# A change to a kernel

A Trainium2 kernel in raw Bass. Each change is traced through the code before it is run; then its result is given, and at the end why.

## The inputs

From the reference program:

~~~python
D_MODEL = 1024
BATCH = 1
SEQ = 512
DEPTH = 1
DEC_BATCH = 1
DEC_SEQ = 512
PAST_LEN = 128
GRID_W = 64
QBLK = 128
D_PLE = 256
EPS = 1e-6
H_A = 4
DH_A = 64
W_A = H_A * 2 * DH_A
H_B = 8
KV_B = 2
REP_B = H_B // KV_B
DH_B = 64
W_B = H_B * DH_B
ROPE_THETA = 10000.0
H_C = 8
DH_C = 64
W_C = H_C * DH_C
NA_ROWS = 8
NA_COLS = 16
T5_BUCKETS = 32
T5_MAX_DIST = 128
IN_SIZES = (
    2 * H_A * DH_A, 2 * H_A * DH_A, W_A, W_A,
    W_B, KV_B * DH_B, KV_B * DH_B, W_B,
    W_C, W_C, W_C, W_C,
    3 * D_MODEL,
)
IN_W = sum(IN_SIZES)
kernel_name = "hybrid_diff_gqa_natten_encoder"
_drawn_inputs = setup_inputs
def setup_inputs(seed: int = 0) -> dict:
    key = jax.random.key(seed)
    ks = jax.random.split(key, 20)
    f32 = jnp.float32
    def nrm(k, shape, scale):
        return jax.random.normal(k, shape, f32) * scale
    return {
        "x_prompt": nrm(ks[0], (BATCH, SEQ, D_MODEL), 1.0),
        "x_sample": nrm(ks[1], (DEC_BATCH, DEC_SEQ, D_MODEL), 1.0),
        "p_prompt": nrm(ks[2], (DEPTH, BATCH, SEQ, D_PLE), 1.0),
        "p_sample": nrm(ks[3], (DEPTH, DEC_BATCH, DEC_SEQ, D_PLE), 1.0),
        "t5_table": nrm(ks[4], (T5_BUCKETS, 2 * H_A), 0.2),
        "pre_norm_g": 1.0 + nrm(ks[5], (DEPTH, D_MODEL), 0.1),
        "w_in": nrm(ks[6], (DEPTH, D_MODEL, IN_W), D_MODEL ** -0.5),
        "lambda_qk": nrm(ks[7], (DEPTH, 4, DH_A), 0.1),
        "subln_g": 1.0 + nrm(ks[8], (DEPTH, 2 * DH_A), 0.1),
        "q_norm_g": 1.0 + nrm(ks[9], (DEPTH, DH_B), 0.1),
        "k_norm_g": 1.0 + nrm(ks[10], (DEPTH, DH_B), 0.1),
        "na_rpb": nrm(ks[11], (DEPTH, H_C, 2 * NA_ROWS - 1, 2 * NA_COLS - 1), 0.2),
        "w_branch_a": nrm(ks[12], (DEPTH, W_A, D_MODEL), W_A ** -0.5),
        "w_branch_b": nrm(ks[13], (DEPTH, W_B, D_MODEL), W_B ** -0.5),
        "w_branch_c": nrm(ks[14], (DEPTH, W_C, D_MODEL), W_C ** -0.5),
        "w_out": nrm(ks[15], (DEPTH, D_MODEL, D_MODEL), D_MODEL ** -0.5),
        "post_norm_g": 1.0 + nrm(ks[16], (DEPTH, D_MODEL), 0.1),
        "w_ple_proj": nrm(ks[17], (DEPTH, D_PLE, D_MODEL), D_PLE ** -0.5),
        "w_ple_gate": nrm(ks[18], (DEPTH, D_MODEL, D_MODEL), D_MODEL ** -0.5),
    }
def setup_inputs(seed=0):
    import zlib
    import numpy as np
    out = dict(_drawn_inputs(seed))
    spreads = {}
    factors = {'q_norm_g': 8.0, 'k_norm_g': 8.0, 'na_rpb': 3.795}
    for name, (base, spread) in spreads.items():
        noise = np.random.default_rng([zlib.crc32(name.encode()), seed]).standard_normal(out[name].shape)
        drawn = base * np.exp(spread * noise) if base else spread * noise
        out[name] = __import__('jax').numpy.asarray(drawn.astype(out[name].dtype))
    for name, factor in factors.items():
        out[name] = (out[name] * factor).astype(out[name].dtype)
    return out
~~~

## The kernel

This version passes the check below. Parts that the changes do not touch are left out, as marked.

~~~python
import concourse.bass as bass
from concourse import mybir
from contextlib import ExitStack
F32 = mybir.dt.float32
F32R = mybir.dt.float32r
ALU = mybir.AluOpType
ACT = mybir.ActivationFunctionType
AX = mybir.AxisListType
P = 128
D = 1024
KC = D // P
TOK = 1024
TILES = TOK // P
GROUPS = 2
SEQ = TOK // GROUPS
QT = SEQ // P
GRID_W = 64
ROWS = SEQ // GRID_W
CB = P // ROWS
HD = 64
UNITS = 4
D_PLE = 256
T5 = 32
REL = 2 * SEQ - 1
ZW = 16 * 6 + 64 * 7 + 16
WIN = (ROWS - 1) * GRID_W + 48
NBIAS = 7 * P
# ... lines 28 to 31 left out
LEAD = 8
# ... lines 33 to 35 left out
C_KEYS = [(0, 2), (0, 3), (1, 4), (2, 4)]
C_BIAS = [0, 2 * P, 2 * P, 5 * P]
N_A = 0
N_KQV = 16
N_MERGE = [19, 42, 74]
# ... lines 41 to 49 stand in the diff
    with ExitStack() as ctx:
        def sb(name, shape, dt=F32):
            return ctx.enter_context(nc.sbuf_tensor(name, shape, dt))
        def sem(name):
            return ctx.enter_context(nc.semaphore(name))
        h_hi = sb("h_hi", [P, KC, TOK], F32R)
        h_lo = sb("h_lo", [P, KC, TOK], F32R)
# ... lines 57 to 64 left out
        vg = sb("vg", [P, TOK])
# ... lines 66 to 68 left out
        tables = sb("tables", [P, 2 * NBIAS + ZW])
        w_hi = sb("w_hi", [P, 2, TOK], F32R)
        w_lo = sb("w_lo", [P, 2, TOK], F32R)
        stage = sb("stage", [P, 2, TOK])
# ... lines 73 to 76 left out
        ps = ctx.enter_context(nc.psum_tensor("ps", [P, 8, 512], F32))
        bias = tables[:, 0:2 * NBIAS].rearrange("p (e n) -> p e n", e=2)
# ... lines 79 to 84 stand in the diff
        ones2 = small[:, 4:6]
        lam_sum = small[:, 6:8]
        lam_exp = small[:, 8:10]
        x_ss = small[:, 16:24]
        x_rstd = small[:, 24:32]
# ... lines 90 to 92 left out
        const_in = sem("const_in")
        x_in = [sem(f"x_in{i}") for i in range(4)]
        lam_summed = sem("lambda_summed")
        lam_exped = sem("lambda_exp")
        ones_ready = sem("ones_ready")
        f_turned = sem("t5_bias_in_psum")
        f_saved = sem("t5_bias_in_sbuf")
        f_stored = sem("t5_bias_in_dram")
        raw_in = sem("raw_bias_in")
        raw_used = sem("raw_bias_spread")
        bias_ready = sem("bias_ready")
        w_in_slot = [sem("stage0_in"), sem("stage1_in")]
        w_hi_done = sem("w_hi_done")
        w_ready = sem("w_split")
        block_done = sem("block_done")
        x_sq = sem("x_squared")
        x_var = sem("x_variance")
        x_pow = sem("x_rstd_ready")
        x_scaled = sem("x_scaled")
        x_turned = sem("x_turned")
        h_hi_done = sem("h_hi_done")
        h_ready = sem("h_split")
        q_hi_done = sem("q_hi_done")
        q_ready = sem("q_split")
        k_hi_done = sem("k_hi_done")
        k_ready = sem("k_split")
        plain = sem("plain_saved")
        turned = sem("plain_turned")
        v_hi_done = sem("v_hi_done")
        v_ready = sem("v_split")
# ... lines 123 to 132 left out
        maxed = sem("max_ready")
# ... lines 134 to 144 left out
        y_ready = sem("y_written")
# ... lines 146 to 153 left out
        y_split = sem("y_split")
        mg_tanh = sem("merge_tanh_done")
        merged = sem("merged")
# ... lines 157 to 159 left out
        pool_entered = sem("gpsimd_entered")
        g_in = sem("post_gain_in")
# ... lines 162 to 167 stand in the diff
        r_pow = sem("out_rstd")
        x2_ready = sem("x2_ready")
        x2_copied = sem("x2_copied")
        x2_turned = sem("x2_turned")
# ... lines 172 to 181 left out
        banks = lambda b: ps[:, b:b + 2, :].rearrange("p b n -> p (b n)")
        flat = lambda t: t[:, :, :].rearrange("p a n -> p (a n)")
        x_row = lambda t: m[:, t, :, :].rearrange("p k q -> p (k q)")
        y_row = lambda i: y[:, bass.ds(i, 1), :].rearrange("p a n -> p (a n)")
        s_row = lambda slot: s[:, slot, :, :].rearrange("p e n -> p (e n)")
        m_tile = lambda t: m[:, bass.ds(t, 1), :, :].rearrange("p t k q -> p (t k q)")
        flat4 = lambda t: t[:, :, :, :].rearrange("p a b n -> p (a b n)")
        y_hi, y_lo = flat4(pt_hi), flat4(pt_lo)
        lhs = [(q_hi, q_lo), (k_hi, k_lo)]
        pg_parts = [(y_hi, y_lo), (h_hi[:, 0:4, :].rearrange("p a n -> p (a n)"), h_lo[:, 0:4, :].rearrange("p a n -> p (a n)"))]
        p_hi, p_lo = flat(v_hi), flat(v_lo)
# ... lines 193 to 198 stand in the diff
        RAW_ROW = [2 * NBIAS + ZW, P]
        def skewed(base, first, dims):
            return bass.AP(tensor=base.tensor, offset=base.offset + first, ap=dims)
# ... lines 202 to 205 left out
        def turned_probs(pt, j, near, both):
            g, qt = divmod(j, QT)
            lo, hi = C_KEYS[qt] if near else (0, QT)
            cols = slice(qt * P, (qt + 1) * P)
# ... lines 210 to 220 left out
            def loop(self, i, per):
                self.start, self.per = self.base + self.n, per
                self.base, self.n = self.start + i * per, 0
            def leave(self, iterations):
                assert self.n == self.per, (self.n, self.per)
                self.base, self.n = self.start + iterations * self.per, 0
        block = ctx.enter_context(nc.Block())
        @block.sync
        def _(sp):
            def load_w(n, slot, src):
                sp.wait_ge(w_ready, LEAD + n - 1)
                sp.dma_start(stage[:, slot, 0:src.shape[-1]], src).then_inc(w_in_slot[slot], 16)
            def one(blocks, i):
                return blocks[bass.ds(i, 1)].rearrange("a p n -> (a p) n")
# ... lines 235 to 244 left out
            def load_rope(gain, swapped):
                sp.dma_start(rope_tab[:, 0:512], rope_cos).then_inc(rope_in, 16)
                sp.dma_start(rope_tab[:, 512:1024], rope_sin).then_inc(rope_in, 16)
                sp.dma_start(rope_tab[:, 1024:1152], gain.broadcast_to([P, P])).then_inc(rope_in, 16)
                sp.dma_start(rope_tab[:, 1152:1280], swapped.broadcast_to([P, P])).then_inc(rope_in, 16)
# ... lines 250 to 279 stand in the diff
                load_w(N_MERGE[0] + f, (N_MERGE[0] + f) % 2, w_gates[f])
            sp.wait_ge(roped, LEAD + 1)
            load_rope(q_g, q_g_swapped)
            load_merge_rest(0)
            with sp.Fori(0, UNITS - 1) as i:
# ... lines 285 to 289 left out
            with sp.Fori(0, UNITS) as i:
                for slot in range(4):
                    load_w(N_C + 4 * i + slot, slot % 2, one(w_qkvg_c, 4 * i + slot))
                    if slot % 2 == 1:
                        half = slot // 2
                        sp.wait_ge(rope_turned, LEAD + UNITS + 1)
                        sp.wait_ge(raw_used, LEAD + 8 + 2 * i + half)
                        row = rpb[bass.ds(2 * i + half, 1), :]
                        sp.dma_start(raw[:, 0:WIN], skewed(row, 0, [[GRID_W, ROWS], [1, CB], [1, WIN]])) \
# ... lines 299 to 308 stand in the diff
            sp.dma_start(p_raw, p_feat).then_inc(p_in, 16)
            for c in range(2):
                load_w(N_PG[0] + c, c, w_pg[c])
            with sp.Fori(1, TILES // 2) as i:
                for c in range(2):
                    load_w(N_PG[0] + 2 * i + c, c, one(w_pg, 2 * i + c))
                    sp.wait_ge(x2_ready, LEAD + 2 * i + c - 1)
                    sp.dma_start(y[:, c, :], one(x_tok, 2 * i + c)).then_inc(xr_in[c], 16)
# ... lines 317 to 336 left out
        def _(pool):
            steps = Steps(pool_step)
            def inv_sqrt(dst, src, signal):
                n = src.shape[-1]
                nc.gpsimd.tensor_tensor(dst, src, neg_half.broadcast_to([P, n]), ALU.pow).then_inc(signal, 1)
# ... lines 342 to 349 stand in the diff
                hi = w_hi[:, slot, 0:width] if hi is None else hi
                nc.gpsimd.tensor_tensor(dst, stage[:, slot, 0:width], f32(hi), ALU.subtract).then_inc(w_ready, 1)
            def split_merge(b, chunks):
                n, slot = N_MERGE[b], N_MERGE[b] % 2
                with pool.Fori(chunks.start, chunks.stop) as f:
# ... lines 355 to 357 left out
            with pool.Fori(0, UNITS) as i:
                split_w(N_A + 4 * i + 1, 1)
                pool.wait_ge(maxed, LEAD + 8 * i)
                for part in range(2):
                    pool.wait_ge(raw_in, 32 * i + 16 * part + 16)
# ... lines 363 to 400 left out
            with pool.Fori(0, UNITS) as i:
                split_w(N_C + 4 * i + 1, 1)
                pool.wait_ge(maxed, LEAD + 8 * (2 * UNITS + i))
                for half in range(2):
                    pool.wait_ge(raw_in, 16 * 8 + 32 * i + 16 * half + 16)
                    first = 0
                    for kind, (t0, nt) in enumerate([(1, 2), (0, 3), (0, 2)]):
                        last = nc.gpsimd.tensor_tensor(
# ... lines 409 to 413 left out
                    last.then_inc(raw_used, 1)
                    pool.wait_ge(raw_used, LEAD + 8 + 2 * i + half + 1)
                pool.sem_inc(bias_ready, 1)
                for k in range(2, 5):
                    split_w(N_C + 4 * i + k, k % 2)
            split_w(N_MERGE[2] + 1, 1)
# ... lines 420 to 435 stand in the diff
                    split_w(N_PG[1] + 2 * i + c, c, dst=pg_parts[1][1][:, cols], width=512,
                            hi=pg_parts[1][0][:, cols])
        @block.tensor
        def _(pe):
            mm = nc.tensor.matmul
            for signal in (f_turned, x_turned, block_done, turned, rope_turned, scores, p_turned, mixed,
                           ss_done, spread, r_done, x2_turned, pe_done):
                pe.sem_inc(signal, LEAD)
# ... lines 444 to 450 left out
            def project(n, slot, bank, chunks=range(KC)):
                if 0 in chunks:
                    pe.wait_ge(w_ready, LEAD + n + 1)
                for k in chunks:
                    done = project_part(slot, bank, k, k == 0, k == KC - 1)
                if KC - 1 in chunks:
                    done.then_inc(block_done, 1)
            def turn(src, bank, signal):
                for t in range(TILES):
                    done = nc.tensor.transpose(banks(bank)[:, t * P:(t + 1) * P], src[:, t * P:(t + 1) * P],
                                               ident[:, :])
                done.then_inc(signal, 1)
# ... lines 463 to 559 left out
            def merge_branch(b, f, n, slot):
                pe.wait_ge(merged, LEAD + b * KC + f)
                pe.wait_ge(w_ready, LEAD + n + 1)
                for c in range(UNITS):
                    if isinstance(f, int) and f == 0:
                        pe.wait_ge(y_split, LEAD + UNITS * b + c + 1)
# ... lines 566 to 570 left out
                done.then_inc(block_done, 1)
            def merge_rest(b):
# ... lines 573 to 576 left out
                with pe.Fori(1, KC // 2 - 1) as j:
                    for c in range(2):
                        f = 2 * j + c
                        merge_branch(b, f, n + 2 + 4 * j + 2 * c, slot)
                        merge_gate(b, f + 2, n + 3 + 4 * j + 2 * c, 1 - slot, c)
                merge_branch(b, 6, n + 14, slot)
# ... lines 583 to 589 stand in the diff
                pe.wait_ge(x_scaled, LEAD + t + 1)
                if t == 3:
                    pe.wait_ge(f_saved, LEAD + 1)
# ... lines 593 to 600 stand in the diff
                n = N_A + 4 * i
                attend_qkv(i, i, n, False, False, GATE_SHARES_A, i, i, squares_taken)
                finish(i, False, False, lambda chunks: project(n + 4, 0, 4, chunks), lambda: project(n + 5, 1, 6))
# ... lines 604 to 609 left out
            pe.wait_ge(w_ready, LEAD + N_KQV + 2)
# ... lines 611 to 697 left out
            pe.wait_ge(merged, LEAD + 2 * KC)
# ... lines 699 to 707 left out
            finish(u, True, True, lambda chunks: project(N_MERGE[2], 0, 4, chunks), lambda: None)
            project(N_MERGE[2] + 1, 1, 6)
# ... lines 710 to 732 stand in the diff
                pe.wait_ge(x2_split, LEAD + t + 1)
                pe.wait_ge(o_ready, LEAD + t - 1)
                for k in range(KC):
                    for part, (a, w) in enumerate([(a_hi, g_hi), (a_hi, g_lo), (a_lo, g_hi)]):
# ... lines 737 to 750 stand in the diff
                with pe.Fori(0, TILES // 2 - 1) as i:
# ... lines 752 to 758 left out
                    turn_x2(last + 2, 0)
# ... lines 760 to 766 stand in the diff
            def split_w(n, slot, uses, dst=None, width=TOK):
                act.wait_ge(w_in_slot[slot], 16 * uses)
                if dst is None:
                    act.wait_ge(block_done, LEAD + n - 1)
                    dst = w_hi[:, slot, 0:width]
                nc.scalar.copy(dst, stage[:, slot, 0:width]).then_inc(w_hi_done, 1)
            def to_hi(dst, bank, scale, signal):
                nc.scalar.activation(dst, banks(bank), ACT.Copy, scale=scale).then_inc(signal, 1)
            def exp_probs(u, t, near, both):
                qt = t % QT
                lo, hi = C_KEYS[qt] if near else (0, QT)
                act.wait_ge(maxed, LEAD + 8 * u + t + 1)
                if both and not near:
                    act.wait_ge(p_turned, LEAD + 8 * u + t - 1)
                for e in range(2):
                    dst = s[:, t % 2, e, 0:(hi - lo) * P]
# ... lines 783 to 877 left out
            def merge_tanh(b, f, n, c):
                act.wait_ge(block_done, LEAD + n + 1)
                act.wait_ge(merged, LEAD + b * KC + f - 1)
                nc.scalar.activation(s_row(c), banks(4 + 2 * c), ACT.Tanh, scale=0.5).then_inc(mg_tanh, 1)
            def merge(b, split_out=None):
                n, slot = N_MERGE[b], N_MERGE[b] % 2
                uses = lambda k: (n + k) // 2 + 1
                def chunk(j, c):
                    k = 2 * c
                    split_w(n + 3 + k + 4 * j, 1 - slot, uses(3 + k) + 2 * j)
                    merge_tanh(b, 2 * j + c + 1, n + 1 + k + 4 * j, 1 - c)
                    split_w(n + 4 + k + 4 * j, slot, uses(4 + k) + 2 * j, width=512)
                for c in range(2):
                    chunk(0, c)
                with act.Fori(1, KC // 2 - 1) as j:
                    for c in range(2):
                        chunk(j, c)
                split_w(n + 15, 1 - slot, uses(15), width=512)
                merge_tanh(b, 7, n + 13, 1)
            act.wait_ge(f_turned, LEAD + 1)
# ... lines 898 to 909 stand in the diff
            split_w(0, 0, 1)
            first_qkv(0, N_A, 1)
            with act.Fori(0, UNITS - 1) as i:
                n, uses = N_A + 4 * i, N_A // 2 + 2 + 2 * i
                attend_qkv(i, n, uses, False, False, 8, i + 1)
# ... lines 915 to 983 left out
            split_w(N_MERGE[2] + 2, 0, N_MERGE[2] // 2 + 2, width=512)
            merge_tanh(2, 0, N_MERGE[2], 0)
            for c in range(UNITS):
# ... lines 987 to 994 stand in the diff
                nc.scalar.activation(lhs[c][0][:, :], m_tile(2 * i + c), ACT.Copy, scale=0.5) \
                    .then_inc(mt_hi_done, 1)
            def out_tile(i, c, last):
                if c == 0:
                    m_hi(i, 1)
                elif not last:
# ... lines 1001 to 1022 stand in the diff
                nc.scalar.copy(p_hi[:, c * 256:(c + 1) * 256], p_raw[:, bass.ds((2 * i + c) * 256, 256)]) \
                    .then_inc(p_hi_done, 1)
            def embed(half, i, c, follow, copy):
# ... lines 1026 to 1030 left out
                if half == 0:
                    split_w(N_PG[1] + 2 * i + c, c, N_PG[1] // 2 + i + 1,
                            dst=pg_parts[1][0][:, bass.ds((2 * i + c) * 512, 512)], width=512)
                act.wait_ge(pe_done, LEAD + t + 1)
# ... lines 1035 to 1046 stand in the diff
                    embed(half, i, 1, (half, i + 1, 0), (half, i + 1, 1))
                embed(half, TILES // 2 - 1, 0, (half, TILES // 2 - 1, 1), (1, 0, 0) if half == 0 else None)
                embed(half, TILES // 2 - 1, 1, *([(1, 0, 0), (1, 0, 1)] if half == 0 else [None, None]))
        @block.vector
        def _(dve):
# ... lines 1052 to 1058 stand in the diff
                dve.sem_inc(signal, LEAD)
            def mean_square(ss, n, signal):
                nc.vector.tensor_scalar(ss, ss, 1.0 / n, EPS, ALU.mult, ALU.add).then_inc(signal, 1)
            def find_max(u, t, near, both):
                qt = t % QT
                lo, hi = C_KEYS[qt] if near else (0, QT)
                width = (hi - lo) * P
                dve.wait_ge(scores, LEAD + 8 * u + t + 1)
                st = stat[:, t % 2, :]
                if both and not near:
                    nc.vector.tensor_reduce(st[:, 2:4], ps[:, 4 + 2 * (t % 2):6 + 2 * (t % 2), :], AX.X, ALU.max,
                                            negate=True).then_inc(maxed, 1)
# ... lines 1071 to 1073 left out
                first = C_BIAS[qt] if near else (QT - 1 - qt) * P
# ... lines 1075 to 1162 left out
            def save_squares(i):
                dve.wait_ge(ss_done, LEAD + i + 1)
                nc.vector.tensor_copy(a_ss[:, bass.ds(8 * i, 8)], ps[:, 2, 0:16:2]).then_inc(ss_saved, 1)
            def split_y(b, c):
                dve.wait_ge(y_hi_done, LEAD + b * UNITS + c + 1)
                sub(y_lo[:, c * TOK:(c + 1) * TOK], y[:, c, :], y_hi[:, c * TOK:(c + 1) * TOK]).then_inc(y_split, 1)
            def merge_add(b, f, n, c):
                dve.wait_ge(mg_tanh, LEAD + b * KC + f + 1)
                dve.wait_ge(block_done, LEAD + n + 1)
                m_f = m[:, :, bass.ds(f, 1), :].rearrange("p t k q -> p t (k q)")
                by_tile = lambda ap: ap.rearrange("p (t q) -> p t q", t=TILES)
                if b == 0:
                    stt(out=m_f, in0=by_tile(s_row(c)), scalar=1.0, in1=by_tile(banks(2)), op0=ALU.add,
                        op1=ALU.mult).then_inc(merged, 1)
                else:
# ... lines 1178 to 1184 stand in the diff
                chunk(0, 0)
                if between:
                    between()
                chunk(0, 1)
                with dve.Fori(1, KC // 2 - 1) as j:
                    steps.loop(j - 1, 0 if b == 0 else 2)
# ... lines 1191 to 1201 stand in the diff
            steps.done(dve, nc.vector.tensor_scalar(subg, subg, 1.0 - LAMBDA_INIT, None, ALU.mult))
# ... lines 1203 to 1222 stand in the diff
                steps.loop(i, 8 + 8)
                dve.wait_ge(bias_ready, LEAD + i + 1)
                attend_qkv(i, N_A + 4 * i, False, False, 8, i)
                finish(i, i, N_A + 4 * i, False, False, 8)
# ... lines 1227 to 1341 left out
            finish(u, last, n, True, True, 5)
            for g in range(GROUPS):
# ... lines 1344 to 1350 stand in the diff
                    op0=ALU.mult, op1=ALU.subtract).then_inc(mt_ready, 1)
            def out_tile(i, c, last):
                if c == 0:
# ... lines 1354 to 1359 stand in the diff
                dve.wait_ge(g_in, 16)
                steps.done(dve, stt(out=s_row(c), in0=banks(2 * c), scalar=x_rstd[:, c:c + 1], in1=vg[:, :],
# ... lines 1362 to 1375 stand in the diff
                sub(lhs[c][1][:, :], banks(4 + 2 * c), lhs[c][0][:, :]).then_inc(x2_split, 1)
                dve.wait_ge(p_hi_done, LEAD + t + 1)
                sub(p_lo[:, c * 256:(c + 1) * 256], p_raw[:, bass.ds((2 * i + c) * 256, 256)],
                    p_hi[:, c * 256:(c + 1) * 256]).then_inc(p_split, 1)
            def embed(half, i, c, follow):
                t = half * TILES + 2 * i + c
                if follow:
                    turned_lo(*follow)
                dve.wait_ge(e_tanh, LEAD + t + 1)
                steps.done(dve, stt(out=e_tile(c), in0=e_tile(c), scalar=1.0, in1=ps[:, 2 + c, :], op0=ALU.add,
                                    op1=ALU.mult))
# ... lines 1387 to 1393 stand in the diff
                    embed(half, i, 0, (half, i, 1))
                    embed(half, i, 1, (half, i + 1, 0))
                steps.leave(TILES // 2 - 1)
# ... lines 1397 to 1407 left out
def kernel(**inputs):
# ... lines 1409 to 1414 left out
    aq, ak, av, ag, bq, bk, bv, bg, cq, ck, cv, cg, mg = np.split(w_in, cuts, axis=1)
    def blocks(w, width):
        k = w.shape[0] // P
        return np.ascontiguousarray(
            w.reshape(k, P, -1, width).transpose(2, 1, 0, 3).reshape(-1, P, k * width))
    def zipped(*ws):
        return np.ascontiguousarray(np.stack([blocks(w, P) for w in ws], 1).reshape(-1, P, D))
# ... lines 1422 to 1427 left out
    queries_b, gates_b = blocks(bq[:, order], P), blocks(bg[:, order], P)
# ... lines 1429 to 1433 left out
    row = np.arange(SEQ) // GRID_W
# ... lines 1435 to 1437 left out
    def rope_rows(a):
        a = np.broadcast_to(a, (SEQ, 2, 2, n_freq)).reshape(ROWS, QT, CB, HD).transpose(0, 2, 1, 3)
        return np.ascontiguousarray(np.tile(a.reshape(P, QT, 1, HD), (1, 1, 2, 1)).reshape(P, -1))
# ... lines 1441 to 1446 left out
    mask = np.zeros((P, 3, 48), np.float32)
    for kind, start in enumerate([np.maximum(qcol - 8, 0), qcol - 8, np.minimum(qcol - 8, 0)]):
        inside = (rel_key[None] >= start[:, None]) & (rel_key[None] < start[:, None] + 16)
        mask[:, kind] = np.where(inside, 0.0, NEG)
# ... lines 1451 to 1458 stand in the diff
        w_branch=np.concatenate([blocks(f["w_branch_a"][0], P), blocks(f["w_branch_b"][0][order], P),
                                 blocks(f["w_branch_c"][0], P)]),
        w_out=np.ascontiguousarray(f["w_out"][0].reshape(KC, P, D)),
        w_pg=np.ascontiguousarray(f["w_ple_gate"][0].reshape(KC, P, 2, 512).transpose(2, 0, 1, 3)
                                  .reshape(2 * KC, P, 512)),
        w_pe=np.ascontiguousarray(f["w_ple_proj"][0].reshape(2, P, D)),
# ... lines 1465 to 1477 left out
    args = {name: nc.dram_tensor(f"in_{name}", a.shape, mybir.dt.from_np(a.dtype), kind="ExternalInput").ap()
            for name, a in data.items()}
    args["f_scratch"] = nc.dram_tensor("f_scratch", (8, TOK), F32, kind="Internal").ap()
    args["out"] = nc.dram_tensor("out", (TILES, P, D), F32, kind="ExternalOutput").ap()
# ... lines 1482 to 1485 left out
~~~

## The check

Each version is built for the chip and then run in the instruction-level simulator with its race detector on. The run must end, and the outputs must be finite and agree with the reference within bounds. A version can fail by a data race, a semaphore race, a deadlock, NaN or inf, wrong values, a read of memory that it has not written, or a refusal by the build. The simulator fills memory that was never written with NaN and refuses most reads of bytes that still belong to an earlier tile.

## Change 1, to the kernel above

~~~diff
--- before.py
+++ after.py
@@ -41,9 +41,10 @@
 N_B = 35
 N_C = 58
 N_OUT = 90
-N_PG = [N_OUT + KC, N_OUT + 2 * KC + 2]
-N_PE = N_OUT + 2 * KC
-def build_program(nc, w_qkvg_a, w_kqv_b, w_qg_b, w_qkvg_c, w_gates, w_branch, w_out, w_pg, w_pe,
+EARLY = KC - 2
+N_PG = [N_OUT + 2, N_OUT + KC + 4]
+N_PE = N_OUT + KC + 2
+def build_program(nc, w_qkvg_a, w_qg_b, w_qkvg_c, w_gates, w_branch, w_out, w_pg, w_pe,
                   x_tok, p_feat, t5_table, t5_onehot, lambda_rows, pre_g, post_g, subln_g,
                   rope_cos, rope_sin, q_g, q_g_swapped, k_g, k_g_swapped, rpb, c_mask, ident_in,
                   f_scratch, out):
@@ -79,6 +80,8 @@
         raw = tables[:, 2 * NBIAS:]
         rope_tab = tables[:, 0:1280]
         rope_buf = tables[:, 1280:1280 + TOK]
+        lambda_in = tables[:, 256:256 + 4 * HD]
+        copy_of_x = [tables[:, c * TOK:(c + 1) * TOK] for c in range(2)]
         neg_half = small[:, 0:1]
         lam = small[:, 1:2]
         subg = small[:, 2:3]
@@ -162,6 +165,11 @@
         xr_in = [sem("x_again0"), sem("x_again1")]
         mt_hi_done = sem("mt_hi_done")
         mt_ready = sem("mt_split")
+        out_w_in = [sem(f"w_out_in{k}") for k in range(EARLY)]
+        out_w_hi_done = sem("w_out_hi_done")
+        out_w_split = sem("w_out_split")
+        first_hi_done = sem("first_mt_hi_done")
+        first_ready = sem("first_mt_split")
         r_done = sem("out_projected")
         r_sq = sem("out_squared")
         r_var = sem("out_variance")
@@ -193,6 +201,8 @@
         p_raw = y[:, 2:4, :].rearrange("p a n -> p (a n)")
         o_tile = lambda c: y[:, c, 0:512]
         e_tile = lambda c: vg[:, c * 512:(c + 1) * 512]
+        out_early = [y[:, k, :] for k in range(UNITS)] + [vg[:, :], rope_buf]
+        FIRST = (KC - 1) * P
         ones_sq = m[:, 7, 0, :]
         y_squares = [x_row(5)[:, 0:SEQ], x_row(6)[:, 0:SEQ]]
         diagonals = [x_row(c)[:, 0:SEQ] for c in range(4)]
@@ -250,30 +260,29 @@
             sp.dma_start(ident[:, :], ident_in).then_inc(const_in, 16)
             sp.dma_start(vg[:, :], pre_g.broadcast_to([P, D])).then_inc(const_in, 16)
             sp.dma_start(tables[0:T5, 0:8], t5_table).then_inc(const_in, 16)
-            sp.dma_start(stage[0:T5, 0, :], t5_onehot).then_inc(const_in, 16)
+            sp.dma_start(y[0:T5, 1, :], t5_onehot).then_inc(const_in, 16)
             sp.dma_start(subg, subln_g).then_inc(const_in, 16)
-            sp.dma_start(stage[:, 1, 0:4 * HD], lambda_rows.broadcast_to([P, 4 * HD])).then_inc(const_in, 16)
+            sp.dma_start(lambda_in, lambda_rows.broadcast_to([P, 4 * HD])).then_inc(const_in, 16)
             sp.dma_start(mask[:, :, :], c_mask).then_inc(const_in, 16)
             for c in range(4):
+                if c == 3:
+                    load_w(N_A, 0, w_qkvg_a[0])
                 sp.dma_start(m[:, 2 * c:2 * c + 2, :, :].rearrange("p t k q -> p t (k q)"),
                              x_tok[2 * c:2 * c + 2].rearrange("t p d -> p t d")).then_inc(x_in[c], 16)
+            load_w(N_A + 1, 1, w_qkvg_a[1])
             sp.wait_ge(f_saved, LEAD + 1)
             sp.dma_start(f_scratch, y[0:8, 0, :]).then_inc(f_stored, 16)
             sp.wait_ge(f_stored, 16)
-            sp.wait_ge(lam_summed, LEAD + 1)
             for c in range(2):
                 sp.sem_inc(o_stored[c], LEAD)
             with sp.Fori(0, UNITS) as i:
-                for slot in range(4):
-                    load_w(N_A + 4 * i + slot, slot % 2, one(w_qkvg_a, 4 * i + slot))
-                    if slot % 2 == 1:
-                        part = slot // 2
-                        sp.wait_ge(raw_used, LEAD + 2 * i + part)
-                        row = f_scratch[bass.ds(2 * i + part, 1), :]
-                        sp.dma_start(raw[:, 0:ZW], skewed(row, 0, [[GRID_W, ROWS], [1, CB], [1, ZW]])) \
-                            .then_inc(raw_in, 16)
-            for n in range(3):
-                load_w(N_KQV + n, n % 2, w_kqv_b[n])
+                for part in range(2):
+                    sp.wait_ge(raw_used, LEAD + 2 * i + part)
+                    row = f_scratch[bass.ds(2 * i + part, 1), :]
+                    sp.dma_start(raw[:, 0:ZW], skewed(row, 0, [[GRID_W, ROWS], [1, CB], [1, ZW]])).then_inc(raw_in, 16)
+                    for k in range(2):
+                        load_w(N_A + 4 * i + 2 + 2 * part + k, k, one(w_qkvg_a, 4 * i + 2 + 2 * part + k))
+            load_w(N_KQV + 2, 0, w_qkvg_a[N_KQV + 2])
             sp.wait_ge(maxed, LEAD + 8 * UNITS)
             load_rope(k_g, k_g_swapped)
             for f in range(2):
@@ -299,10 +308,14 @@
                             .then_inc(raw_in, 16)
             load_merge_start(2)
             load_merge_rest(2)
-            with sp.Fori(0, KC // 2) as i:
-                for slot in range(2):
-                    load_w(N_OUT + 2 * i + slot, slot, one(w_out, 2 * i + slot))
-            sp.wait_ge(merged, LEAD + 3 * KC)
+            sp.wait_ge(y_split, LEAD + 3 * UNITS)
+            sp.wait_ge(y_ready, LEAD + 6 * UNITS)
+            sp.wait_ge(maxed, LEAD + 24 * UNITS)
+            for k in range(EARLY):
+                sp.dma_start(out_early[k], w_out[k]).then_inc(out_w_in[k], 16)
+            for k in range(2):
+                load_w(N_OUT + k, k, w_out[EARLY + k])
+            sp.wait_ge(out_w_split, LEAD + EARLY)
             sp.dma_start(vg[:, :], post_g.broadcast_to([P, D])).then_inc(g_in, 16)
             for c in range(2):
                 sp.dma_start(y[:, c, :], x_tok[c]).then_inc(xr_in[c], 16)
@@ -342,8 +355,9 @@
             for signal in (raw_used, bias_ready, x_pow, head_pow, y_pow, r_pow, v_zeroed, w_ready, pool_step):
                 pool.sem_inc(signal, LEAD)
             steps.done(pool, nc.gpsimd.memset(neg_half, -0.5))
-            pool.wait_ge(x_var, LEAD + 1)
-            inv_sqrt(x_rstd, x_ss, x_pow)
+            for c in range(TILES // 2):
+                pool.wait_ge(x_var, LEAD + c + 1)
+                inv_sqrt(x_rstd[:, 2 * c:2 * c + 2], x_ss[:, 2 * c:2 * c + 2], x_pow)
             def split_w(n, slot, dst=None, width=TOK, hi=None):
                 pool.wait_ge(w_hi_done, LEAD + n + 1)
                 dst = w_lo[:, slot, 0:width] if dst is None else dst
@@ -420,16 +434,21 @@
             split_w(N_MERGE[2] + 2, 0, width=512)
             split_merge(2, range(0, KC - 2))
             split_w(N_MERGE[2] + 15, 1, width=512)
-            for k in range(KC):
-                split_w(N_OUT + k, k % 2, dst=h_lo[:, k, :], hi=h_hi[:, k, :])
-            with pool.Fori(0, TILES // 2) as i:
+            for k in range(2):
+                split_w(N_OUT + k, k, dst=h_lo[:, EARLY + k, :], hi=h_hi[:, EARLY + k, :])
+            def out_tile(i, c, last):
+                cols = bass.ds((2 * i + c) * 512, 512)
+                split_w(N_PG[0] + 2 * i + c, c, dst=y_lo[:, cols], width=512, hi=y_hi[:, cols])
+                if last:
+                    for k in range(2):
+                        split_w(N_PE + k, k, dst=w_lo[:, k, :])
+                pool.wait_ge(r_var, LEAD + 2 * i + c + 1)
+                inv_sqrt(x_rstd[:, c:c + 1], x_ss[:, c:c + 1], r_pow)
+            with pool.Fori(0, TILES // 2 - 1) as i:
                 for c in range(2):
-                    cols = bass.ds((2 * i + c) * 512, 512)
-                    split_w(N_PG[0] + 2 * i + c, c, dst=y_lo[:, cols], width=512, hi=y_hi[:, cols])
-                    pool.wait_ge(r_var, LEAD + 2 * i + c + 1)
-                    inv_sqrt(x_rstd[:, c:c + 1], x_ss[:, c:c + 1], r_pow)
+                    out_tile(i, c, False)
             for c in range(2):
-                split_w(N_PE + c, c, dst=w_lo[:, c, :])
+                out_tile(TILES // 2 - 1, c, c == 1)
             with pool.Fori(0, TILES // 2) as i:
                 for c in range(2):
                     cols = bass.ds((2 * i + c) * 512, 512)
@@ -583,7 +602,7 @@
                 merge_branch(b, 7, n + 15, 1 - slot)
             pe.wait_ge(const_in, 16 * 7)
             for c in range(2):
-                done = mm(ps[0:8, c, :], tables[0:T5, 0:8], stage[0:T5, 0, c * 512:(c + 1) * 512],
+                done = mm(ps[0:8, c, :], tables[0:T5, 0:8], y[0:T5, 1, c * 512:(c + 1) * 512],
                           start=True, stop=True)
             done.then_inc(f_turned, 1)
             for t in range(TILES):
@@ -593,8 +612,14 @@
                 if t >= 4:
                     pe.wait_ge(h_ready, LEAD + t - 3)
                 turn(x_row(t), (2 + 2 * t) % 8, x_turned)
-            pe.wait_ge(h_ready, LEAD + TILES)
-            project(N_A, 0, 4)
+            pe.wait_ge(w_ready, LEAD + N_A + 1)
+            for g in range(GROUPS):
+                pe.wait_ge(h_ready, LEAD + (g + 1) * QT)
+                for k in range(KC):
+                    for part, (w, h) in enumerate([(w_hi, h_hi), (w_hi, h_lo), (w_lo, h_hi)]):
+                        done = mm(ps[:, 4 + g, :], w[:, 0, k * P:(k + 1) * P], h[:, k, g * SEQ:(g + 1) * SEQ],
+                                  start=k == 0 and part == 0, stop=k == KC - 1 and part == 2)
+            done.then_inc(block_done, 1)
             project(N_A + 1, 1, 6)
             project(N_A + 2, 0, 0)
             with pe.Fori(0, UNITS - 1) as i:
@@ -710,23 +735,31 @@
             outputs_taken(3 * UNITS)
             merge_branch(2, 0, N_MERGE[2] + 2, 0)
             merge_rest(2)
-            with pe.Fori(0, TILES // 2) as i:
-                for c in range(2):
-                    a_hi, a_lo = lhs[c]
+            def out_tile(i, c):
+                a_hi, a_lo = lhs[c]
+                first = isinstance(i, int) and i == 0 and c == 0
+                if first:
+                    pe.wait_ge(out_w_split, LEAD + EARLY)
+                    pe.wait_ge(first_ready, LEAD + 1)
+                    pe.wait_ge(merged, LEAD + 3 * KC - 1)
+                else:
                     pe.wait_ge(mt_ready, LEAD + 2 * i + c + 1)
                     pe.wait_ge(x2_ready, LEAD + 2 * i + c - 1)
-                    for k in range(KC):
-                        pe.wait_ge(w_ready, LEAD + N_OUT + k + 1)
-                        for part, (a, w) in enumerate([(a_hi, h_hi), (a_hi, h_lo), (a_lo, h_hi)]):
-                            for nb in range(2):
-                                done = mm(ps[:, 2 * c + nb, :], a[:, k * P:(k + 1) * P],
-                                          w[:, k, nb * 512:(nb + 1) * 512],
-                                          start=k == 0 and part == 0, stop=k == KC - 1 and part == 2)
-                    done.then_inc(r_done, 1)
+                for k in range(KC):
+                    if first and k >= EARLY:
+                        pe.wait_ge(w_ready, LEAD + N_OUT + k - EARLY + 1)
+                    if first and k == KC - 1:
+                        pe.wait_ge(mt_ready, LEAD + 1)
+                    for part, (a, w) in enumerate([(a_hi, h_hi), (a_hi, h_lo), (a_lo, h_hi)]):
+                        for nb in range(2):
+                            done = mm(ps[:, 2 * c + nb, :], a[:, k * P:(k + 1) * P],
+                                      w[:, k, nb * 512:(nb + 1) * 512],
+                                      start=k == 0 and part == 0, stop=k == KC - 1 and part == 2)
+                done.then_inc(r_done, 1)
             def turn_x2(t, c):
                 pe.wait_ge(x2_copied, LEAD + t + 1)
                 pe.wait_ge(x2_split, LEAD + t - 1)
-                turn(s_row(c), 4 + 2 * c, x2_turned)
+                turn(copy_of_x[c], 4 + 2 * c, x2_turned)
             def embed(t, c, half):
                 a_hi, a_lo = lhs[c]
                 g_hi, g_lo = pg_parts[half]
@@ -737,14 +770,22 @@
                         mm(ps[:, c, :], a[:, k * P:(k + 1) * P], w[:, k * 512:(k + 1) * 512],
                            start=k == 0 and part == 0, stop=k == KC - 1 and part == 2)
                 pe.wait_ge(p_split, LEAD + t + 1)
+                pe.wait_ge(x2_ready, LEAD + TILES)
                 for k in range(2):
                     for part, (a, w) in enumerate([(p_hi, w_hi), (p_hi, w_lo), (p_lo, w_hi)]):
                         done = mm(ps[:, 2 + c, :], a[:, (2 * c + k) * P:(2 * c + k + 1) * P],
                                   w[:, k, half * 512:(half + 1) * 512],
                                   start=k == 0 and part == 0, stop=k == 1 and part == 2)
                 done.then_inc(pe_done, 1)
-            pe.wait_ge(x2_ready, LEAD + TILES)
+            for c in range(2):
+                out_tile(0, c)
+            with pe.Fori(1, TILES // 2 - 1) as i:
+                for c in range(2):
+                    out_tile(i, c)
+            out_tile(TILES // 2 - 1, 0)
             turn_x2(0, 0)
+            out_tile(TILES // 2 - 1, 1)
+            pe.wait_ge(x2_ready, LEAD + TILES - 1)
             for half in range(2):
                 pe.wait_ge(w_ready, LEAD + N_PG[half] + KC)
                 pe.wait_ge(w_ready, LEAD + N_PE + 2)
@@ -760,7 +801,7 @@
                 embed(last + 1, 1, half)
         @block.scalar
         def _(act):
-            for signal in (f_saved, x_sq, h_hi_done, lam_exped, w_hi_done, q_hi_done, k_hi_done, v_hi_done,
+            for signal in (f_saved, x_sq, h_hi_done, out_w_hi_done, first_hi_done, lam_exped, w_hi_done, q_hi_done, k_hi_done, v_hi_done,
                            plain, squared, exped, scaled, pt_hi_done, tanh_done, y_sq, y_hi_done, mg_tanh,
                            mt_hi_done, x2_copied, r_sq, x2_hi_done, p_hi_done, e_tanh):
                 act.sem_inc(signal, LEAD)
@@ -898,12 +939,16 @@
             nc.scalar.copy(y[0:8, 0, :], ps[0:8, 0:2, :].rearrange("p b n -> p (b n)")).then_inc(f_saved, 1)
             act.wait_ge(lam_summed, LEAD + 1)
             nc.scalar.activation(lam_exp, lam_sum, ACT.Exp).then_inc(lam_exped, 1)
-            for t in range(TILES):
+            def square_x(t):
                 act.wait_ge(x_in[t // 2], 16)
                 act.wait_ge(x_sq, LEAD + t - 1)
                 nc.scalar.activation(y[:, 2 + t % 2, :], x_row(t), ACT.Square, accum_out=x_ss[:, t:t + 1]) \
                     .then_inc(x_sq, 1)
+            for t in range(5):
+                square_x(t)
             for t in range(TILES):
+                if t + 5 < TILES:
+                    square_x(t + 5)
                 act.wait_ge(x_turned, LEAD + t + 1)
                 nc.scalar.copy(h_hi[:, :, t * P:(t + 1) * P],
                                banks((2 + 2 * t) % 8).rearrange("p (k q) -> p k q", k=KC)).then_inc(h_hi_done, 1)
@@ -987,8 +1032,17 @@
                 split_y(2, c)
             merge(2)
             act.wait_ge(block_done, LEAD + N_MERGE[2] + 14)
-            for k in range(KC):
-                split_w(N_OUT + k, k % 2, (N_OUT + k) // 2 + 1, dst=h_hi[:, k, :])
+            for k in range(EARLY):
+                act.wait_ge(out_w_in[k], 16)
+                nc.scalar.copy(h_hi[:, k, :], out_early[k]).then_inc(out_w_hi_done, 1)
+            act.wait_ge(merged, LEAD + 3 * KC - 1)
+            nc.scalar.activation(lhs[0][0][:, 0:FIRST], x_row(0)[:, 0:FIRST], ACT.Copy, scale=0.5) \
+                .then_inc(first_hi_done, 1)
+            for k in range(2):
+                split_w(N_OUT + k, k, N_OUT // 2 + 1, dst=h_hi[:, EARLY + k, :])
+            act.wait_ge(merged, LEAD + 3 * KC)
+            nc.scalar.activation(lhs[0][0][:, FIRST:], x_row(0)[:, FIRST:], ACT.Copy, scale=0.5) \
+                .then_inc(mt_hi_done, 1)
             def m_hi(i, c):
                 act.wait_ge(r_done, LEAD + 2 * i + c - 1)
                 act.wait_ge(merged, LEAD + 3 * KC)
@@ -1001,22 +1055,21 @@
                     m_hi(i + 1, 0)
                 split_w(N_PG[0] + 2 * i + c, c, N_PG[0] // 2 + i + 1,
                         dst=y_hi[:, bass.ds((2 * i + c) * 512, 512)], width=512)
+                if last and c == 0:
+                    copy_x2(0, 0, 0)
+                    copy_x2(0, 0, 1)
+                if last and c == 1:
+                    for k in range(2):
+                        split_w(N_PE + k, k, N_PE // 2 + 1, dst=w_hi[:, k, :])
+                    turned_hi(0, 0, 0)
                 act.wait_ge(r_done, LEAD + 2 * i + c + 1)
                 act.wait_ge(x2_ready, LEAD + 2 * i + c - 1)
                 nc.scalar.activation(s_row(c), banks(2 * c), ACT.Square, accum_out=x_ss[:, c:c + 1]) \
                     .then_inc(r_sq, 1)
-            m_hi(0, 0)
-            with act.Fori(0, TILES // 2 - 1) as i:
-                for c in range(2):
-                    out_tile(i, c, False)
-            for c in range(2):
-                out_tile(TILES // 2 - 1, c, True)
-            for c in range(2):
-                split_w(N_PE + c, c, N_PE // 2 + 1, dst=w_hi[:, c, :])
             def turned_hi(half, i, c):
                 t = half * TILES + 2 * i + c
                 act.wait_ge(x2_turned, LEAD + t + 1)
-                act.wait_ge(r_done, LEAD + TILES)
+                act.wait_ge(r_done, LEAD + TILES - 1 + (0 if isinstance(t, int) and t == 0 else 1))
                 act.wait_ge(pe_done, LEAD + t - 1)
                 to_hi(lhs[c][0][:, :], 4 + 2 * c, 1.0, x2_hi_done)
                 act.wait_ge(p_in, 16)
@@ -1035,12 +1088,14 @@
                 act.wait_ge(o_ready, LEAD + t - 1)
                 nc.scalar.activation(e_tile(c), ps[:, c, :], ACT.Tanh, scale=0.5).then_inc(e_tanh, 1)
             def copy_x2(half, i, c):
-                act.wait_ge(x2_ready, LEAD + TILES)
+                act.wait_ge(x2_ready, LEAD + (TILES if not isinstance(i, int) or i or half else c + 1))
                 act.wait_ge(x2_turned, LEAD + half * TILES + 2 * i + c - 1)
-                nc.scalar.copy(s_row(c), m_tile(2 * i + c)).then_inc(x2_copied, 1)
-            copy_x2(0, 0, 0)
-            copy_x2(0, 0, 1)
-            turned_hi(0, 0, 0)
+                nc.scalar.copy(copy_of_x[c], m_tile(2 * i + c)).then_inc(x2_copied, 1)
+            with act.Fori(0, TILES // 2 - 1) as i:
+                for c in range(2):
+                    out_tile(i, c, False)
+            for c in range(2):
+                out_tile(TILES // 2 - 1, c, True)
             for half in range(2):
                 with act.Fori(0, TILES // 2 - 1) as i:
                     embed(half, i, 0, (half, i, 1), (half, i + 1, 0))
@@ -1052,7 +1107,7 @@
             steps = Steps(dve_step)
             sub = lambda out, whole, hi: nc.vector.tensor_tensor(out, whole, f32(hi), ALU.subtract)
             stt = nc.vector.scalar_tensor_tensor
-            for signal in (ones_ready, lam_summed, x_var, x_scaled, h_ready, q_ready, k_ready, v_ready,
+            for signal in (ones_ready, lam_summed, x_var, x_scaled, h_ready, out_w_split, first_ready, q_ready, k_ready, v_ready,
                            head_var, rotated, roped, maxed, lam_scale, normed, pt_ready, gate_ready, y_ready, ss_saved, a_var,
                            diag_ready, y_normed, y_split, merged, mt_ready, r_var, x2_ready, x2_split,
                            p_split, o_ready, dve_step):
@@ -1178,7 +1233,7 @@
                     steps.done(dve, stt(out=s_row(c), in0=s_row(c), scalar=1.0, in1=banks(2), op0=ALU.add,
                                         op1=ALU.mult))
                     nc.vector.tensor_tensor(m_f, m_f, by_tile(s_row(c)), ALU.add).then_inc(merged, 1)
-            def merge(b, between=None):
+            def merge(b, between=None, before_6=None, before_7=None):
                 n, slot = N_MERGE[b], N_MERGE[b] % 2
                 def chunk(j, c):
                     merge_add(b, 2 * j + c, n + 2 + 2 * c + 4 * j, c)
@@ -1191,11 +1246,15 @@
                     for c in range(2):
                         chunk(j, c)
                 steps.leave(KC // 2 - 2)
+                if before_6:
+                    before_6()
                 merge_add(b, 6, n + 14, 0)
+                if before_7:
+                    before_7()
                 merge_add(b, 7, n + 15, 1)
             dve.wait_ge(const_in, 16 * 7)
             steps.done(dve, nc.vector.memset(ones2, 1.0))
-            rows = stage[:, 1, 0:4 * HD].rearrange("p (a b d) -> p a b d", a=2, b=2)
+            rows = lambda_in.rearrange("p (a b d) -> p a b d", a=2, b=2)
             prod = s[:, 0, 0, 0:2 * HD].rearrange("p (a d) -> p a d", a=2)
             steps.done(dve, nc.vector.tensor_tensor(prod, rows[:, :, 0, :], rows[:, :, 1, :], ALU.mult))
             nc.vector.tensor_reduce(lam_sum, prod, AX.X, ALU.add).then_inc(lam_summed, 1)
@@ -1203,20 +1262,26 @@
             dve.wait_ge(lam_exped, LEAD + 1)
             steps.done(dve, nc.vector.tensor_tensor(lam, lam_exp[:, 0:1], lam_exp[:, 1:2], ALU.subtract))
             steps.done(dve, nc.vector.tensor_scalar(lam, lam, LAMBDA_INIT, None, ALU.add))
-            dve.wait_ge(x_sq, LEAD + TILES)
-            mean_square(x_ss, D, x_var)
-            dve.wait_ge(x_pow, LEAD + 1)
             def h_lo_part(t):
                 dve.wait_ge(h_hi_done, LEAD + t + 1)
                 sub(h_lo[:, :, t * P:(t + 1) * P], banks((2 + 2 * t) % 8).rearrange("p (k q) -> p k q", k=KC),
                     h_hi[:, :, t * P:(t + 1) * P]).then_inc(h_ready, 1)
-            for t in range(TILES):
-                stt(out=x_row(t), in0=x_row(t), scalar=x_rstd[:, t:t + 1], in1=vg[:, :], op0=ALU.mult,
-                    op1=ALU.mult).then_inc(x_scaled, 1)
-                if t >= 2:
-                    h_lo_part(t - 2)
-            for t in range(TILES - 2, TILES):
-                h_lo_part(t)
+            def mean_square_x(c):
+                dve.wait_ge(x_sq, LEAD + 2 * c + 2)
+                mean_square(x_ss[:, 2 * c:2 * c + 2], D, x_var)
+            mean_square_x(0)
+            for c in range(TILES // 2):
+                dve.wait_ge(x_pow, LEAD + c + 1)
+                for t in range(2 * c, 2 * c + 2):
+                    stt(out=x_row(t), in0=x_row(t), scalar=x_rstd[:, t:t + 1], in1=vg[:, :], op0=ALU.mult,
+                        op1=ALU.mult).then_inc(x_scaled, 1)
+                if c + 1 < TILES // 2:
+                    mean_square_x(c + 1)
+                if c >= 1:
+                    h_lo_part(2 * c - 2)
+                    h_lo_part(2 * c - 1)
+            h_lo_part(TILES - 2)
+            h_lo_part(TILES - 1)
             dve.wait_ge(f_stored, 16)
             first_qkv(0, N_A, 0)
             with dve.Fori(0, UNITS - 1) as i:
@@ -1344,7 +1409,19 @@
                 take_y(u, last, g, False)
             for c in range(UNITS):
                 split_y(2, c)
-            merge(2)
+            def out_w_lo(chunks):
+                for k in chunks:
+                    dve.wait_ge(out_w_hi_done, LEAD + k + 1)
+                    sub(h_lo[:, k, :], out_early[k], h_hi[:, k, :]).then_inc(out_w_split, 1)
+            def first_lo():
+                out_w_lo(range(4, EARLY))
+                dve.wait_ge(first_hi_done, LEAD + 1)
+                stt(out=lhs[0][1][:, 0:FIRST], in0=x_row(0)[:, 0:FIRST], scalar=0.5,
+                    in1=f32(lhs[0][0][:, 0:FIRST]), op0=ALU.mult, op1=ALU.subtract).then_inc(first_ready, 1)
+            merge(2, before_6=lambda: out_w_lo(range(4)), before_7=first_lo)
+            dve.wait_ge(mt_hi_done, LEAD + 1)
+            stt(out=lhs[0][1][:, FIRST:], in0=x_row(0)[:, FIRST:], scalar=0.5, in1=f32(lhs[0][0][:, FIRST:]),
+                op0=ALU.mult, op1=ALU.subtract).then_inc(mt_ready, 1)
             def m_lo(i, c):
                 dve.wait_ge(mt_hi_done, LEAD + 2 * i + c + 1)
                 stt(out=lhs[c][1][:, :], in0=m_tile(2 * i + c), scalar=0.5, in1=f32(lhs[c][0][:, :]),
@@ -1354,6 +1431,8 @@
                     m_lo(i, 1)
                 elif not last:
                     m_lo(i + 1, 0)
+                if last and c == 1:
+                    turned_lo(0, 0, 0)
                 dve.wait_ge(r_sq, LEAD + 2 * i + c + 1)
                 mean_square(x_ss[:, c:c + 1], D, r_var)
                 dve.wait_ge(r_pow, LEAD + 2 * i + c + 1)
@@ -1362,14 +1441,6 @@
                                     op0=ALU.mult, op1=ALU.mult))
                 dve.wait_ge(xr_in[c], 16 * (i + 1))
                 nc.vector.tensor_tensor(m_tile(2 * i + c), s_row(c), y[:, c, :], ALU.add).then_inc(x2_ready, 1)
-            m_lo(0, 0)
-            with dve.Fori(0, TILES // 2 - 1) as i:
-                steps.loop(i, 2)
-                for c in range(2):
-                    out_tile(i, c, False)
-            steps.leave(TILES // 2 - 1)
-            for c in range(2):
-                out_tile(TILES // 2 - 1, c, True)
             def turned_lo(half, i, c):
                 t = half * TILES + 2 * i + c
                 dve.wait_ge(x2_hi_done, LEAD + t + 1)
@@ -1387,7 +1458,13 @@
                 dve.wait_ge(o_stored[c], LEAD + 16 * (half * (TILES // 2) + i))
                 stt(out=o_tile(c), in0=e_tile(c), scalar=0.5, in1=m_tile(2 * i + c)[:, half * 512:(half + 1) * 512],
                     op0=ALU.mult, op1=ALU.add).then_inc(o_ready, 1)
-            turned_lo(0, 0, 0)
+            with dve.Fori(0, TILES // 2 - 1) as i:
+                steps.loop(i, 2)
+                for c in range(2):
+                    out_tile(i, c, False)
+            steps.leave(TILES // 2 - 1)
+            for c in range(2):
+                out_tile(TILES // 2 - 1, c, True)
             for half in range(2):
                 with dve.Fori(0, TILES // 2 - 1) as i:
                     steps.loop(i, 2)
@@ -1451,8 +1528,7 @@
     rpb = np.zeros((8, 2 * ROWS - 1, 64), np.float32)
     rpb[:, :, 16:47] = f["na_rpb"][0][:, ::-1, ::-1]
     data = dict(
-        w_qkvg_a=zipped(aq, ak, av, ag),
-        w_kqv_b=np.stack([blocks(bk, P)[0], queries_b[0], blocks(bv, P)[0]]),
+        w_qkvg_a=np.concatenate([zipped(aq, ak, av, ag), blocks(bk, P), queries_b[0:1], blocks(bv, P)]),
         w_qg_b=np.stack([queries_b[1], gates_b[0], queries_b[2], gates_b[1], queries_b[3], gates_b[2], gates_b[3]]),
         w_qkvg_c=zipped(cq, ck, cv, cg),
         w_gates=blocks(mg, P),
~~~

### Trace

1. The diff in order.
   - Constants: EARLY=6, N_PG=[92,102], N_PE=100. `w_kqv_b` is folded into `w_qkvg_a`.
   - New views: `lambda_in` (tables 256:512), `copy_of_x` (tables 0:2048), `out_early` (y rows 0-3, vg, `rope_buf`).
   - New semaphores: `out_w_in`, `out_w_hi_done`, `out_w_split`, `first_hi_done`, `first_ready`.
   - SP: the onehot goes to `y[0:T5,1,:]`, weights 0 and 1 load earlier, the A loop is re-cut, w_out loads early.
   - Pool: `x_rstd` in four pieces, 2 w_out splits, the w_pe split moves into the last out tile.
   - PE: the first projection is split by group into banks 4 and 5; tile 0 of the output is peeled; `turn_x2` reads `copy_of_x`.
   - ACT: squares interleave with h copies; early w_out halves; x2 copies move up.
   - DVE: pairwise mean squares, `out_w_lo`, `first_lo`, moved `turned_lo`.
   - Host: one concatenated array.

2. Numbering. w_out chunks 6 and 7 are n=90,91; gate half 0 is 92..99; w_pe 100,101; gate half 1 102..109. Slot n%2 has use count n//2+1: `N_PG[0] // 2 + i + 1` = 47 at n=92 and `N_PE // 2 + 1` = 51 at n=100. These agree. The array has 16+1+1+1 = 19 rows, and the largest index is `N_KQV + 2` = 18.

3. A loop on SP. The order was loads 0,1, raw, 2,3, raw, 4,5. The new order is loads 0,1 ahead, then raw, 2,3, raw, 4,5, and at i=3 loads 16,17, then 18: the same sequence. At i=0, load 3 needs w_ready 8+2, which is split 1, issued by Pool before its raw wait. Raw part 1 needs raw_used 9, given by part 0. No cycle appears here.

4. Is `lambda_in` overwritten by Pool's bias while DVE reads it, now that `sp.wait_ge(lam_summed, LEAD + 1)` is gone? Pool first waits `x_var`, which DVE gives only after `lam_exped`; that follows `lam_summed`. The read is finished by then. The t5 table (columns 0:8) is read before `f_turned`, and onehot in y row 1 is apart from f in row 0 and squares in rows 2,3.

5. Squares. ACT does 0..4, then 5,6,7 ahead of h copies 0,1,2. `mean_square_x(1)` needs x_sq 8+4, met; `mean_square_x(2)` needs 8+6, met by square 5 before any x_turned wait; `mean_square_x(3)` needs square 7, which follows h copies 0 and 1, both fed by scaled tiles 0 and 1. `x_ss` slices are disjoint by pair. No deadlock.

6. First projection. PE issues all eight turns first: `turn(x_row(t), (2 + 2 * t) % 8, x_turned)`. Banks: t=0→2, 1→4, 2→6, 3→0, 4→2, 5→4, 6→6, 7→0, each a pair. Tile 5 thus occupies banks 4 and 5 the second time. Turn 7 waits `h_ready` ≥ LEAD+4, so tiles 0..3 are evacuated.
   Next comes `pe.wait_ge(w_ready, LEAD + N_A + 1)`, then for g=0 `pe.wait_ge(h_ready, LEAD + (g + 1) * QT)` = LEAD+4, and matmuls into `ps[:, 4 + g, :]`, bank 4. Before, the wait was `h_ready` ≥ LEAD+TILES, covering tile 5.

7. Who still reads tile 5 in bank 4? ACT's h_hi copy for t=5, and DVE's `h_lo_part(5)`, which reads `banks((2 + 2 * t) % 8)` = banks 4,5 and raises h_ready to LEAD+6. Does w_ready order them? Split 0 on Pool waits `w_hi_done` LEAD+1, incremented by ACT's `split_w(0, 0, 1)`, which stands after the whole h_hi loop. That places ACT's copy ahead of the matmul. ACT's copy 7 needs x_turned LEAD+8, and turn 7 needs h_ready LEAD+4 and x_scaled LEAD+8, which DVE gives before `h_lo_part(4)` and `(5)`, so no chain from ACT passes through h_lo 5.
   On Pool, the waits before the printed splits are x_var up to LEAD+4. DVE issues `mean_square_x(3)` in its c=2 trip, before `h_lo_part(4)` and `(5)` in c=3. So x_var carries nothing about h_lo 5. `f_stored` and const_in do not either. The line holding split 0 itself is left out; nothing printed around it waits on h_ready.

8. Consequence. PE group 0 writes bank 4 across all partitions while DVE may still be reading tile 5's chunks 0..3 from bank 4. `h_ready` at LEAD+4 proves h_lo 0..3 only. The Trainium skill's page on PSUM says that a TensorE write and a VectorE read of one bank and quadrant at the same time raise a collision, and that nothing in hardware arbitrates. In practice ACT's copies 6,7 and the split may take longer than DVE's subtraction, but no wait says so. Group 1 waits LEAD+8, so bank 5 is safe.

9. Output weights. ACT's h_hi overwrite follows block_done LEAD+88, after the last merge gate. `merge_tanh(2,7)` waits merged LEAD+22, so DVE's `before_6` comes after adds 0..5: no cycle. `first_hi` needs merged LEAD+23 (add 6), and DVE then waits for it before add 7: consistent. SP's early loads wait y_split LEAD+12, y_ready LEAD+24, maxed LEAD+96; vg's last readers are left out, so that buffer is not fully settled. post_g into vg waits out_w_split LEAD+6.

10. Tail. `turned_hi(0,0,0)` waits r_done LEAD+7; tile 7 uses lhs[1] and banks 2,3, so lhs[0] and bank 4 are free. Embed's banks 0,1 follow x2_ready LEAD+7, and banks 2,3 follow `x2_ready, LEAD + TILES`. `copy_of_x` overwrites `rope_buf` long after its split. ACT's last tile needs w_pe before x2_ready LEAD+8; the SP lines that load it are left out.

11. Weighing: the numbering, lambda buffer and peeled tile hold as far as printed. The one access that nothing orders is group 0's write of bank 4 against DVE's `h_lo_part(5)`, met early in the run. A race report there is the expected first failure; only a detector that goes by actual times would let it by.

Verdict before the run: it fails with a data race (chance of passing: 14 in 100).

### Result

The version failed with a data race.

~~~text
PsumBankConflict: PSUM bank conflict (core 0): PE WRITE(ps) and the earlier DVE READ(ps) both use PSUM bank 4, partitions 0-31, and nothing orders them: the earlier instruction is DVE instruction #24 and engine PE is only synchronized with DVE instructions through #22.
Prior Instruction I-7016 : DVE TensorTensor wait:S[h_hi_done]>=14 out=[dt.float32r@h_lo_set+640:[[8192, 128], [1024, 8], [1, 128]]] in=[dt.float32@ps_set+2048:[[4096, 128], [1, 1024]], dt.float32@h_hi_set+640:[[8192, 128], [1024, 8], [1, 128]]] op=AluOpType.subtract  update:S[h_split]++1
Current Instruction I-957 :  PE Matmult wait:S[h_split]>=12 out=[dt.float32@ps_set+2048:[[4096, 128], [1, 512]]] in=[dt.float32r@h_hi_set:[[8192, 128], [1, 512]], dt.float32r@w_hi_set:[[2048, 128], [1, 128]]] start_tensor_calc=True stop_tensor_calc=False tile_size=(128, 128) tile_position=(0, 0) 
~~~

## Trying a fix

Steps 7 and 8 found this fault. The PE line waits h_split>=12, which is LEAD+4. The DVE line is h_lo_part(5): column offset 640 and h_hi_done>=14, reading bank 4. Its increment makes h_ready LEAD+6, so group 0 must wait for that count; group 1 already waits for LEAD+8.

~~~diff
--- before.py
+++ after.py
@@ -615,5 +615,5 @@
             pe.wait_ge(w_ready, LEAD + N_A + 1)
             for g in range(GROUPS):
-                pe.wait_ge(h_ready, LEAD + (g + 1) * QT)
+                pe.wait_ge(h_ready, LEAD + (QT + 2, TILES)[g])
                 for k in range(KC):
                     for part, (w, h) in enumerate([(w_hi, h_hi), (w_hi, h_lo), (w_lo, h_hi)]):
~~~

Count LEAD+6 follows h_lo_part(5), and that part follows ACT's copy of tile 5, so both readers of banks 4 and 5 are done. Group 0 still starts before tiles 6 and 7 are split. DVE reaches the count without needing any projection, so no deadlock arises. The remaining risk is a second fault hidden behind this early one, in the output tail or in left-out readers of vg and rope_buf; the printed waits there look sufficient. Chance of passing: 79 in 100.

The patched version passed the check.

The pass confirms that group 0 is now ordered behind the readers of tile 5; it was not run on a chip. The patch cures the fault and gives up group 0's overlap with `h_lo_part(4)` and `h_lo_part(5)`. "Group 0 still starts before tiles 6 and 7 are split" is allowed, not assured: `w_ready` already places it after ACT's last copy, so only DVE's `h_lo_part(6)` and `h_lo_part(7)` may remain.

## Why change 1 failed

The deciding rule is in the message and in the Trainium skill's page on PSUM: two engines on one bank and quadrant at once raise an error and can corrupt reads. Group 0 writes the same quadrants, and the very columns, that `h_lo_part(5)` still has to read, so it must follow that read, although it consumes only tiles 0 to 3. Before the change, `pe.wait_ge(h_ready, LEAD + TILES)` gave both orders at once. A chip would raise that error and could give wrong values if the accesses overlapped; that overlap was not run.

The trace in hindsight. Steps 6 to 8 decided it. Step 7 rested partly on the left-out line holding Pool's split 0; the message, which orders PE only through DVE #22, settles that it brought no order. Step 9 left vg's last readers open and step 10 the `w_pe` loads; the patched version changes neither, so its pass settles both for the simulator only.

To carry over. When a wait for all tiles is narrowed to the tiles whose data is consumed, check separately who still reads the PSUM bank about to be written, because the old count may also have guarded that bank's reuse.
